# A change to a kernel

A Trainium2 kernel in raw Bass. Each change is traced through the code before it is run; then its result is given, and at the end why.

## The inputs

From the reference program:

~~~python
D_MODEL = 1024
BATCH = 1
SEQ = 256
DEPTH = 2
GRID_W = 64
N_HEADS = 16
HEAD_DIM = D_MODEL // N_HEADS
MAX_WIN_ROWS = 8
WIN_COLS = 16
COL_QBLOCK = 16
COL_BAND = COL_QBLOCK + WIN_COLS
NEG_INF = -1e30
CONV_WIDTH = 3
PEER_HEADS = 8
PEER_N_KEYS = 128
PEER_N_EXPERTS = PEER_N_KEYS * PEER_N_KEYS
PEER_TOPK = 16
PEER_KEY_DIM = 256
PEER_HALF_DIM = PEER_KEY_DIM // 2
PEER_TOK_CHUNK = 128
N_MIXERS = 2
RMS_EPS = 1e-6
HEAD_DIM_2 = 64
ROPE_THETA = 10000.0
NORM_EPS = 1e-6
Q_BLOCK = 128
NEG_INF_2 = -1e30
FORCE_SELECT = 1e9
NSA_HEADS = 8
NSA_KV_GROUPS = 2
NSA_HEADS_PER_GROUP = NSA_HEADS // NSA_KV_GROUPS
NSA_CMP_LEN = 32
NSA_CMP_STRIDE = 16
NSA_SEL_LEN = 64
NSA_SEL_TOPK = 16
NSA_WINDOW = 512
NSA_BRANCHES = 3
MOBA_HEADS = 8
MOBA_BLOCK = 256
MOBA_TOPK = 3
MEM_LEN = 256
MEM_HEADS = 4
RET_HEADS = 4
RET_QK_DIM = D_MODEL // RET_HEADS
RET_V_DIM = 2 * D_MODEL // RET_HEADS
RET_CHUNK = 128
NSA_Q_W = NSA_HEADS * HEAD_DIM_2
NSA_KV_W = NSA_KV_GROUPS * HEAD_DIM_2
def setup_inputs(seed=0):
    out = dict(first_inputs(seed))
    for name, value in second_inputs(seed + 1).items():
        if name != "x":
            out[name + "_2"] = value
    return out
def setup_inputs(seed=0):
    import zlib
    import numpy as np
    out = dict(_drawn_inputs(seed))
    spreads = {}
    factors = {'norm_ffn': 4.047,
     'l0_norm_g_2': 8.0,
     'l0_nsa_gate_b_2': 8.0,
     'l0_cmp_pe_k_2': 8.0,
     'l0_cmp_pe_v_2': 3.538,
     'l1_norm_g_2': 2.773,
     'l1_w_mem_kv_2': 3.07,
     'mem_norm_g_2': 8.0,
     'final_norm_g_2': 2.791}
    for name, (base, spread) in spreads.items():
        noise = np.random.default_rng([zlib.crc32(name.encode()), seed]).standard_normal(out[name].shape)
        drawn = base * np.exp(spread * noise) if base else spread * noise
        out[name] = jnp.asarray(drawn.astype(out[name].dtype))
    for name, factor in factors.items():
        out[name] = (out[name] * factor).astype(out[name].dtype)
    return out
~~~

## The kernel

This version passes the check below. Parts that the changes do not touch are left out, as marked.

~~~python
import math
from contextlib import ExitStack
import numpy as np
import concourse.bass as bass
from concourse import mybir
F32 = mybir.dt.float32
F32R = mybir.dt.float32r
BF16 = mybir.dt.bfloat16
U32 = mybir.dt.uint32
I32 = mybir.dt.int32
ALU = mybir.AluOpType
ACT = mybir.ActivationFunctionType
AX = mybir.AxisListType.X
P = 128
SEQ, D = 256, 1024
TT = SEQ // P
KT = D // P
CHUNK = 512
# ... lines 19 to 22 left out
NA_HEADS, HEAD = 16, 64
PEER_HEADS, N_KEYS, TOPK = 8, 128, 16
HP = 2 * PEER_HEADS
HK = PEER_HEADS * TOPK
NSA_HEADS, NSA_GROUPS = 8, 2
CMP_LEN, CMP_STRIDE = 32, 16
N_CMP = (SEQ - CMP_LEN) // CMP_STRIDE + 1
MOBA_HEADS, MEM_HEADS = 8, 4
RET_HEADS, RET_QK, RET_V = 4, 256, 512
# ... lines 32 to 47 left out
ARENA = 32768
L_QT, L_KT, L_V, L_BIAS, L_O, L_OT = 0, 2048, 4096, 6144, 14336, 16384
P_LOW = 16384
P_QT, P_SC, P_KEYS, P_TOP = P_LOW, P_LOW + 4096, P_LOW + 8192, P_LOW + 10240
# ... lines 52 to 58 left out
O_PROJ, O_ROPED, O_T = 0, 13312, 17408
O_DECAY = 22016
O_YT = O_ROPED
UNIT = 1024
# ... lines 63 to 75 stand in the diff
        self.at = {}
        self.bank, self.turn, self.own = [], [], []
        self.filled, self.told = [0] * 8, [0] * 8
        self.next = {ring: 0 for ring in self.RINGS}
    def add(self, name, count=1, own=True, ring="all"):
        for _ in range(count):
            b = self.RINGS[ring][self.next[ring] % len(self.RINGS[ring])]
            self.next[ring] += 1
            self.at.setdefault(name, []).append(len(self.bank))
# ... lines 85 to 135 left out
def build(nc, d, out):
    ctx = ExitStack()
    with ctx:
# ... lines 139 to 141 left out
        def sem(name):
            if name not in sems:
                sems[name] = ctx.enter_context(nc.semaphore(name))
            return sems[name]
        place_at = [(nc.sbuf_base + 63) // 64 * 64]
        def place(name, shape, dt=F32, at=None):
            size = math.prod(shape[1:]) * (2 if dt == BF16 else 4)
            if at is None:
                at = place_at[0]
                place_at[0] += (size + 63) // 64 * 64
            place_of[name] = at
            return nc.alloc_sbuf_tensor_at(name, list(shape), dt, offset=at)
        place_of = {}
        resid = place("resid", [P, TT, D])
        xh, xl = place("xh", [P, KT, SEQ], F32R), place("xl", [P, KT, SEQ], F32R)
# ... lines 157 to 163 stand in the diff
        iota = place("iota", [P, TOPK])
        convw = place("convw", [P, KT, 3])
        pos_i = place("pos_i", [P, TT], I32)
        gate_b = place("gate_b", [P, 24])
        pe_k = place("pe_k", [P, CMP_LEN])
        pe_v = place("pe_v", [P, CMP_LEN])
        w2k = place("w2k", [P, 2, HEAD])
        w2v = place("w2v", [P, HEAD])
        ret_stats = place("ret_stats", [P, RET_HEADS * TT, 2])
        bn = place("bn", [P, 6])
        assert place_at[0] <= nc.sbuf_usable_end, (place_at[0], nc.sbuf_usable_end)
        def parts(name, words, tiles):
            size = tiles * SEQ
            return [place(f"{name}_{p}", [P, tiles, SEQ], F32R, place_of["arena"] + 4 * (words + k * size))
                    for k, p in enumerate("hl")]
        na_out = parts("na_out", L_OT, KT)
        conv_out = parts("conv_out", C_YT, KT)
        mem_in_T = parts("mem_in", E_T, KT)
        ev_out = parts("ev_out", E_YT, EVEN_OUT // P)
# ... lines 183 to 198 stand in the diff
        def view(off, *shape):
            n = math.prod(shape)
            names = "abcd"[:len(shape)]
            v = arena[:, off:off + n]
# ... lines 203 to 206 left out
        def aux_view(off, *shape):
            n = math.prod(shape)
            names = "abcd"[:len(shape)]
            v = aux[:, off:off + n]
# ... lines 211 to 217 left out
        def weight(name, w, cols, order=None):
            first_unit[name], chunk_end[name] = len(units), []
            for c in order or range(-(-cols // CHUNK)):
                c0 = c * CHUNK
# ... lines 222 to 274 left out
        def bank(j):
            return banks[J.bank[j]]
        filled = [sem(f"bank{b}_filled") for b in range(8)]
        read = [sem(f"bank{b}_read") for b in range(8)]
        def wait_filled(eng, j):
            if j in unit_of:
                eng.wait_ge(units_used, unit_of[j])
# ... lines 282 to 289 left out
        const_loaded = sem("const_loaded")
        N_CONST = 12
        norm_loaded = sem("identity_and_gains_loaded")
        x_loaded = sem("x_loaded")
        landed = [sem(f"raw{s}_landed") for s in range(RAW)]
        hi_ready, lo_ready = sem("unit_high_ready"), sem("unit_low_ready")
        units_used = sem("units_used")
        x_whole, x_high, x_low = sem("x_whole"), sem("x_high"), sem("x_low")
        extra_loaded = {n: sem(f"{n}_loaded") for n in ("bias", "keys", "cmpw", "decay", "gain", "mem", "masks", "lanes")}
        residual_ready = sem("residual_ready")
        RES = {n: i + 1 for i, n in enumerate(("wo", "peer0", "conv", "peer1", "between", "even", "odd"))}
        dve_step, act_step = sem("dve_step"), sem("act_step")
        squared, scale_ready = sem("norm_squared"), sem("norm_scale_ready")
        exponent = sem("exponent_set")
        summed, row_scale = sem("norm_summed"), sem("norm_row_scale")
        ret_shifted = sem("ret_variance_shifted")
        ret_var, ret_scale = sem("ret_variance"), sem("ret_scale")
# ... lines 307 to 314 stand in the diff
        roped = sem("roped")
        cmp_ready, cmp_exp_in, cmp_exp = sem("cmp_ready"), sem("cmp_exp_in"), sem("cmp_exp")
        tables = sem("rope_tables")
        stored_out = sem("output_stored")
        nsa_gate = sem("nsa_gate")
        silu_done = sem("silu_done")
        ret_ready = sem("ret_scores_ready")
        conv_ready = sem("conv_ready")
        final_ready = sem("final_ready")
        gate_in = sem("gate_in")
        angle_ready = sem("angle_ready")
        def unit_wait(base, i):
            return i * 4 + base
# ... lines 328 to 346 left out
        acts = view(0, N_KEYS, SEQ)
# ... lines 348 to 354 left out
        def half(t, h, a, b):
# ... lines 356 to 416 left out
        w1 = {"k": view(E_W1K, CMP_LEN, HEAD), "v": view(E_W1V, CMP_LEN, HEAD)}
# ... lines 418 to 430 left out
        def _(sp):
            for t in range(TT):
                sp.dma_start(resid[:, t, :], d["x"][t * P:(t + 1) * P, :]).then_inc(x_loaded, 16)
            def load(n):
                src, kts, cols = units[n]
# ... lines 436 to 440 left out
            while n < len(units):
# ... lines 442 to 446 left out
                for name in ("w_upT", "w_down"):
                    with sp.Fori(0, N_KEYS // RAW) as i:
                        for k in range(RAW):
                            sp.wait_ge(lo_ready, unit_wait(n + k - RAW + 1, i))
# ... lines 451 to 459 left out
        def _(pool):
# ... lines 461 to 487 left out
            def dump(name):
                if DEBUG:
                    pool.wait_ge(residual_ready, 4 * RES[name])
                    pool.dma_start(d["dbg"][RES[name] - 1], resid[:]).then_inc(sem("dbg"), 16)
            for layer, done in enumerate(("wo", "conv")):
                row_scales()
                pool.dma_start(view(P_KEYS, HP, N_KEYS), d["keysT"][layer])\
                    .then_inc(extra_loaded["keys"], 16)
                pool.wait_ge(x_low, XG[f"norm_peer{layer}"] + 4)
                pool.dma_start(lanes[:], d["c_lanes"].partition_broadcast(P)).then_inc(extra_loaded["lanes"], 16)
                dump(done)
                if layer == 1:
                    pool.wait_ge(units_used, first_unit["down1"] + HALF)
# ... lines 501 to 507 stand in the diff
                dump(("peer0", "peer1")[layer])
            pool.dma_start(inv_freq, d["c_inv_freq"].partition_broadcast(P)).then_inc(extra_loaded["masks"], 16)
            pool.dma_start(causal, d["c_causal"]).then_inc(extra_loaded["masks"], 16)
            pool.dma_start(cmp_mask, d["c_cmp_mask"]).then_inc(extra_loaded["masks"], 16)
            row_scales()
            for kv in "kv":
                for g in range(NSA_GROUPS):
                    pool.dma_start(w1[kv][g * HEAD:(g + 1) * HEAD], d[f"w1_{kv}"])\
# ... lines 516 to 530 left out
        def _(pe):
            at = [0]
# ... lines 533 to 539 left out
            def done(ins, j):
                ins.then_inc(filled[J.bank[j]], 1)
# ... lines 542 to 556 left out
            def project(name, forms, lhs, tiles=KT, k=0, after=lambda u: None, ready=None):
                for form in forms:
                    js = [take(name, k), take(name, k + 1)]
                    k += 2
                    for k0 in range(0, tiles, UKT):
                        n = unit[0]
                        cols = units[n][2]
# ... lines 564 to 566 left out
                        for part in range(2):
                            pe.wait_ge((hi_ready, lo_ready)[part], n + 1)
                            for kk in range(UKT):
                                kt = k0 + kk
                                for xp in range(2 - part):
# ... lines 572 to 574 left out
                                    for b in range(2):
# ... lines 576 to 578 left out
                                        elif form == "T" or b == 0:
                                            for m in range(2):
                                                c0 = (2 * b + m) * P
# ... lines 582 to 590 left out
                        last.then_inc(units_used, 1)
# ... lines 592 to 624 left out
            def peer(layer):
                project(f"query{layer}", "TTTT", x_in, ready=norm_parts(f"peer{layer}"))
                qT = view(P_QT, HP, SEQ)
                keys = view(P_KEYS, HP, N_KEYS)
                pe.wait_ge(extra_loaded["keys"], 16 * (layer + 1))
                for k in range(8):
# ... lines 631 to 634 left out
                    for i in range(4):
                        last = pe.matmul(bank(j)[:, i * P:(i + 1) * P], lhsT=qT[:, 4 * q + i, t * P:(t + 1) * P],
                                         rhs=keys[:, 4 * q + i, :], start=True, stop=True)
                    done(last, j)
# ... lines 639 to 645 stand in the diff
                    if t >= 2 or not isinstance(i, int):
                        pe.wait_ge(gelu_done, unit_wait(N_KEYS * layer + t - 1, i))
                    for part in range(2):
                        pe.wait_ge((hi_ready, lo_ready)[part], unit_wait(n + 1, i))
                        for k in range(KT):
                            for xp in range(2 - part):
                                last = pe.matmul(banks[b][:, 0:SEQ], lhsT=w[part][:, k, :], rhs=x_in[xp][:, k, :],
                                                 start=(k == 0 and part == 0 and xp == 0), stop=(k == KT - 1 and part == 1))
                    last.then_inc(units_used, 1)
                def down(t, i=0, start=False, stop=False):
                    n = d0 + t
                    g = [x[:, t % SPLIT, :] for x in (gh, gl)]
                    for part in range(2):
                        pe.wait_ge((hi_ready, lo_ready)[part], unit_wait(n + 1, i))
                        w = (wh, wl)[part][:, n % SPLIT, :]
                        for gp in range(2 - part):
                            if part == 0:
                                pe.wait_ge((g_high, g_low)[gp], unit_wait(N_KEYS * layer + t + 1, i))
                            for m in range(TT):
                                for h in range(2):
                                    last = pe.matmul(banks[4 + 2 * m + h][:, :], lhsT=g[gp][:, m * P:(m + 1) * P],
# ... lines 667 to 718 stand in the diff
                            down(k, i)
                    norm("mem", view(0, TT, D))
                with pe.Fori((3 * HALF // 8) if layer else HALF // 4, N_KEYS // 4 - 1) as i:
                    for k in range(4):
                        down(k, i)
                for t in range(N_KEYS - 4, N_KEYS):
                    down(t, stop=(t == N_KEYS - 1))
                unit[0] += 2 * N_KEYS
            def even_steps(c, u):
                for kind, k in EVEN_PLAN.get((c, u), ()):
# ... lines 729 to 758 left out
                    elif kind == "cmp_S":
# ... lines 760 to 763 left out
                        for hh in range(4):
                            h = 2 * hh + k
                            for t in range(TT):
                                c0 = (hh * TT + t) * 16
# ... lines 768 to 870 left out
        def _(act):
            def step(ins):
                ins.then_inc(act_step, 1)
                act.wait_ge(act_step, count("act"))
# ... lines 875 to 879 left out
            def high(n, i=0):
                kts, cols = (1, UNIT) if units[n] is None else units[n][1:]
                act.wait_ge(landed[n % RAW], i * 16 + 16 * (n // RAW + 1))
                if n >= SPLIT:
                    act.wait_ge(units_used, unit_wait(n - SPLIT + 1, i))
                act.activation(wh[:, n % SPLIT, 0:kts * cols], raw[:, n % RAW, 0:kts * cols], ACT.Copy)\
                    .then_inc(hi_ready, 1)
# ... lines 887 to 890 left out
            def split_x(name, dst, count_=4, whole=None):
                for g in range(count_):
                    n = XG[name] + g
                    if whole is None:
                        j = J.of(name, g)
                        wait_filled(act, j)
                        act.activation(dst[0][:, 2 * g:2 * g + 2, :].rearrange("p a b -> p (a b)"), bank(j)[:, :],
                                       ACT.Copy).then_inc(x_high, 1)
                    else:
                        act.wait_ge(x_whole, whole(g)[0])
                        act.activation(whole(g)[1], whole(g)[2], ACT.Copy).then_inc(x_high, 1)
# ... lines 902 to 916 left out
            def attention(name, order, heads, base, some=None):
                for kind, a in order if some is None else [order[k] for k in some]:
                    n, family = base + a, heads[a][0]
                    if kind == "S":
                        act.wait_ge(scores_shifted, n + 1)
                        for t in range(TT):
                            row = s_buf[:, n % 3, t, 0:key_tiles(family, t) * P]
                            ins = act.activation(row, row, ACT.Exp,
# ... lines 925 to 928 left out
                        ins.then_inc(weights_ready, 1)
# ... lines 930 to 933 left out
            def peer(layer):
# ... lines 935 to 939 left out
                sc = view(P_SC, TT, HP, N_KEYS)
# ... lines 941 to 943 left out
                u0, d0 = first_unit[f"up{layer}"], first_unit[f"down{layer}"]
                assert issued[0] == u0 + SPLIT
                def gelu(t, i=0):
                    act.wait_ge(units_used, unit_wait(u0 + t + 1, i))
                    dst = acts[:, bass.ds(i * 4 + t, 1), :].rearrange("p a b -> p (a b)")
                    act.activation(dst, banks[t % 2][:, 0:SEQ], ACT.Gelu).then_inc(gelu_done, 1)
                def tiles(t0, t1):
                    with act.Fori(0, (t1 - t0) // 4) as i:
# ... lines 952 to 979 stand in the diff
                            high(d0 + k, i)
                            gated_high(k, i)
                    for t in range(t1 - (t1 - t0) % 4, t1):
# ... lines 983 to 991 stand in the diff
                    gated_tiles(MEM_SPLIT, N_KEYS)
                issued[0] = d0 + N_KEYS
                if layer == 1:
                    highs(first_unit["mem0"])
            def even_steps(c, u):
                for kind, k in EVEN_PLAN.get((c, u), ()):
# ... lines 998 to 1000 left out
                    elif kind == "hid":
# ... lines 1002 to 1099 left out
        def _(dve):
            def step(ins):
                ins.then_inc(dve_step, 1)
                dve.wait_ge(dve_step, count("dve"))
            def tell(ins, s, n):
                ins.then_inc(s, 1)
                dve.wait_ge(s, n)
            def read_out(ins, j):
                ins.then_inc(read[J.bank[j]], 1)
                wait_read(dve, j)
            tt, ts, stt = dve.tensor_tensor, dve.tensor_scalar, dve.scalar_tensor_tensor
            issued = [0]
            def low(n, i=0):
                kts, cols = (1, UNIT) if units[n] is None else units[n][1:]
                dve.wait_ge(hi_ready, unit_wait(n + 1, i))
                tt(wl[:, n % SPLIT, 0:kts * cols], raw[:, n % RAW, 0:kts * cols],
                   wh[:, n % SPLIT, 0:kts * cols].bitcast(F32), ALU.subtract).then_inc(lo_ready, 1)
# ... lines 1117 to 1184 left out
            def attention(name, order, heads, base, mask, scale, finish, some=None):
                for kind, a in order if some is None else [order[k] for k in some]:
                    n = base + a
                    if kind == "S":
# ... lines 1189 to 1193 left out
                        if heads[a][0] in CAUSAL:
                            for t in range(TT):
                                w = key_tiles(heads[a][0], t) * P
                                ins = stt(s[:, t, 0:w], bank(j)[:, t * SEQ:t * SEQ + w], scale, m[:, t, 0:w],
                                          ALU.mult, ALU.add)
                            read_out(ins, j)
                            for t in range(TT):
                                w = key_tiles(heads[a][0], t) * P
                                ins = dve.tensor_reduce(top[:, t:t + 1], s[:, t, 0:w], AX, ALU.max, negate=True)
# ... lines 1203 to 1211 left out
                    elif kind == "O":
# ... lines 1213 to 1218 left out
            def peer(layer):
                u0, d0 = first_unit[f"up{layer}"], first_unit[f"down{layer}"]
                lows(u0)
                sc = view(P_SC, TT, HP, N_KEYS)
# ... lines 1223 to 1229 stand in the diff
                at = P_TOP + TT * 3 * HK
                off = [at]
                def scratch(*shape):
                    v = view(off[0], *shape)
                    off[0] += math.prod(shape)
                    return v
                sv = scratch(HP, TOPK)
                si = scratch(HP, TOPK)
                si_f = scratch(HP, TOPK)
                rest = scratch(N_KEYS)
                cand = scratch(PEER_HEADS, CANDS)
                rest2 = scratch(CANDS)
                best = scratch(PEER_HEADS, TOPK)
                pos_u = scratch(PEER_HEADS, TOPK)
                part = scratch(5, HK)
# ... lines 1245 to 1252 stand in the diff
                    pstep(dve.match_replace(tmp, values[:, 0:8], src, LOWEST))
                    pstep(dve.max(values[:, 8:16], tmp))
                    pstep(dve.max_index(index[:, 8:16].bitcast(U32), values[:, 8:16], tmp))
                def pstep(ins, columns=HK):
                    step(ins)
                    between(columns)
                wait_read(dve, J.of(f"scores{layer}", 7))
                for t in range(TT):
# ... lines 1261 to 1277 left out
                    for i, (n, op) in enumerate(((4, ALU.logical_shift_right), (2, ALU.logical_shift_right),
                                                 (NARROW - 1, ALU.bitwise_and), (TOPK - NARROW, ALU.bitwise_and),
                                                 (0, ALU.logical_shift_right))):
                        pstep(ts(part[:, i].bitcast(U32), pu, n, None, op))
                    pstep(dve.tensor_copy(part_f, part.bitcast(U32)), 5 * HK)
                    pstep(stt(part_f[:, 0], part_f[:, 1], float(WIDE * TOPK // NARROW - WIDE), part_f[:, 0],
                              ALU.subtract, ALU.max))
                    pstep(stt(part_f[:, 3], part_f[:, 4], float(WIDE * TOPK), part_f[:, 3], ALU.is_lt, ALU.mult))
                    pstep(tt(part_f[:, 1], part_f[:, 2], part_f[:, 3], ALU.add))
                    sih = si_f.rearrange("p (h s) k -> p h s k", s=2)
                    for i in range(2):
                        a = part_f[:, i].rearrange("p (h k) -> p h k", k=TOPK).unsqueeze(3)\
                            .to_broadcast([P, PEER_HEADS, TOPK, TOPK])
                        lane = iota[:, 0:TOPK].unsqueeze(1).unsqueeze(1).to_broadcast([P, PEER_HEADS, TOPK, TOPK])
                        pstep(tt(pick, a, lane, ALU.is_equal), HK * TOPK)
                        pstep(tt(pick, pick, sih[:, :, i].unsqueeze(2).to_broadcast([P, PEER_HEADS, TOPK, TOPK]), ALU.mult),
# ... lines 1294 to 1305 stand in the diff
                    step(dve.reciprocal(red, red))
                    tell(tt(g, g, red.unsqueeze(2).to_broadcast([P, PEER_HEADS, TOPK]), ALU.mult), top_ready, 4 * layer + 2 + t + 1)
                for t in range(TT):
# ... lines 1309 to 1397 stand in the diff
                            low(d0 + k, i)
                            gated_low(k, i)
                    for t in range(t1 - (t1 - t0) % 4, t1):
# ... lines 1401 to 1409 stand in the diff
                    gated_tiles(MEM_SPLIT, N_KEYS)
                issued[0] = d0 + N_KEYS
                if layer == 1:
                    lows(first_unit["mem0"])
                dve.wait_ge(units_used, d0 + N_KEYS)
                for c in range(2):
                    for t in range(TT):
                        r = resid[:, t, c * CHUNK:(c + 1) * CHUNK]
                        updated(tt(r, banks[4 + 2 * t + c][:, :], r, ALU.add))
# ... lines 1419 to 1429 left out
            def na_finish(a, j, r):
                for t in range(TT):
                    ins = ts(na_o[:, t, a * HEAD:(a + 1) * HEAD], bank(j)[:, t * HEAD:(t + 1) * HEAD], r[:, t:t + 1],
# ... lines 1433 to 1520 left out
            def even_steps(c, u):
                for kind, k in EVEN_PLAN.get((c, u), ()):
# ... lines 1523 to 1557 left out
                    elif kind == "kvc":
# ... lines 1559 to 1561 left out
                        for i in range(4):
                            ins = dve.tensor_copy(vbd[32 * i:32 * i + 32, k, i, :], bank(j)[32 * i:32 * i + 32, 64:64 + HEAD])
# ... lines 1564 to 1566 left out
                    elif kind == "cmp_S":
# ... lines 1568 to 1572 left out
                        for t in range(TT):
                            ins = stt(cmp_s[:, t, k:8:2, 0:N_CMP], src[:, :, t, 0:N_CMP], HEAD ** -0.5,
# ... lines 1575 to 1603 left out
            def ev_finish(a, j, r):
# ... lines 1605 to 1610 left out
                for t in range(TT):
                    o = bank(j)[:, t * HEAD:(t + 1) * HEAD]
                    if name in ("nsa_s", "nsa_w"):
                        dst = nsa_o[:, t, h * HEAD:(h + 1) * HEAD]
                        ins = stt(dst, o, r[:, t:t + 1], dst, ALU.mult, ALU.add)
                    else:
                        z = EVEN["mz" if name == "moba" else "ez"] + h * HEAD
                        dst = ev_proj[:, t, z:z + HEAD]
                        ins = stt(dst, o, r[:, t:t + 1], dst, ALU.mult, ALU.mult)
# ... lines 1620 to 1631 left out
            def om_finish(a, j, r):
                if a == 0:
                    dve.wait_ge(silu_done, 4)
                for t in range(TT):
                    z = ODD["ez"] + a * HEAD
                    dst = od_proj[:, t, z:z + HEAD]
                    ins = stt(dst, bank(j)[:, t * HEAD:(t + 1) * HEAD], r[:, t:t + 1], dst, ALU.mult, ALU.mult)
                read_out(ins, j)
            def odd_steps(c, u):
                for kind, k in ODD_PLAN.get((c, u), ()):
# ... lines 1642 to 1648 left out
                    elif kind == "ret_S":
# ... lines 1650 to 1657 left out
                        ins = stt(ret_buf[:, k % 2, 2], bank(j)[:, SEQ:SEQ + P], RET_QK ** -0.5, decay[:, k, 0:P],
# ... lines 1659 to 1698 left out
def constants():
    q, k = np.arange(SEQ)[:, None], np.arange(SEQ)[None, :]
    causal = np.where(k <= q, 0.0, NEG).reshape(TT, P, SEQ).transpose(1, 0, 2)
    n = np.arange(16)[None, :]
    seen = (n * CMP_STRIDE + CMP_LEN - 1 <= q) & (n < N_CMP)
    cmp_mask = np.stack([np.where(seen, 0.0, NEG), seen * 1.0]).reshape(2, TT, P, 16).transpose(2, 0, 1, 3)
    f = np.float32
    inv = np.concatenate([f(1) / f(10000.0) ** (np.arange(0, 64, 2, dtype=f) / f(64)),
                          f(1) / f(10000.0) ** np.linspace(0, 1, RET_ROPE, dtype=f)])
    log_g = np.log(f(1) - f(2) ** (f(-5) - np.arange(RET_HEADS, dtype=f))).astype(f)
    dist = (k[0][None, :] - np.arange(P)[:, None]).astype(f)
    decay = np.where(dist[:, None] >= 0, np.exp(np.maximum(dist, 0)[:, None] * log_g[None, :, None]), 0)
# ... lines 1711 to 1717 stand in the diff
    from concourse.bass_utils import run_bass_kernel_spmd as _run
    i = {name: np.asarray(a) for name, a in inputs.items()}
    gains = np.stack([i["norm_mix"][0], i["norm_ffn"][0], i["norm_mix"][1], i["norm_ffn"][1],
                      i["mem_norm_g_2"], i["l0_norm_g_2"], i["l1_norm_g_2"]])
    arrays = {
        "x": i["x"][0], "mem": i["mem_2"][0],
        "positions": i["positions_2"].reshape(TT, P).T,
        "gains": gains.reshape(len(NORMS), KT, P).transpose(2, 0, 1),
# ... lines 1726 to 1729 left out
        "conv_w": i["conv_w_conv"][0].reshape(3, KT, P).transpose(2, 1, 0),
        "peer_w_query": i["peer_w_query"],
        "keysT": i["peer_sub_keys"].reshape(2, HP, N_KEYS, P).transpose(0, 3, 1, 2),
        "w_upT": i["peer_w_up"].reshape(2 * N_KEYS, N_KEYS, KT, P).transpose(0, 3, 2, 1).reshape(2 * N_KEYS, P, KT * N_KEYS),
        "w_down": i["peer_w_down"].reshape(2 * N_KEYS, N_KEYS, D),
        "l0_w_in_2": i["l0_w_in_2"], "l0_w_out_2": i["l0_w_out_2"], "l0_w_mem_kv_2": i["l0_w_mem_kv_2"],
        "l1_w_in_2": i["l1_w_in_2"], "l1_w_out_2": i["l1_w_out_2"], "l1_w_mem_kv_2": i["l1_w_mem_kv_2"],
        "gate_b": i["l0_nsa_gate_b_2"],
        "pe_k": np.concatenate([i["l0_cmp_pe_k_2"].T] * 2), "pe_v": np.concatenate([i["l0_cmp_pe_v_2"].T] * 2),
        "w1_k": i["l0_cmp_w1_k_2"].transpose(1, 0, 2), "w1_v": i["l0_cmp_w1_v_2"].transpose(1, 0, 2),
# ... lines 1740 to 1746 stand in the diff
        fed[f"in_{name}"] = a
        d[name] = nc.dram_tensor(f"in_{name}", a.shape, mybir.dt.from_np(a.dtype), kind="ExternalInput").ap()
    out = nc.dram_tensor("out_rows", (SEQ, D), F32, kind="ExternalOutput").ap()
    if DEBUG:
        d["dbg"] = nc.dram_tensor("dbg", (7, P, TT, D), F32, kind="ExternalOutput").ap()
    build(nc, d, out)
    r = _run(nc, [fed], core_ids=[0])
    return r.results[0]["out_rows"].reshape(1, SEQ, D)
~~~

## The check

Each version is built for the chip and then run in the instruction-level simulator with its race detector on. The run must end, and the outputs must be finite and agree with the reference within bounds. A version can fail by a data race, a semaphore race, a deadlock, NaN or inf, wrong values, a read of memory that it has not written, or a refusal by the build. The simulator fills memory that was never written with NaN and refuses most reads of bytes that still belong to an earlier tile. The race detector takes semaphore waits and drains, with what follows from them, as order. Queue order serves between TensorE's matmuls and transposes, except in the row-tile case below; on another engine it does not order a compute instruction's write after an earlier compute instruction's read, whatever the distance. It also counts as data races, when nothing orders them, two engines on one PSUM bank and 32-partition quadrant, reads included; two matmuls from different row tiles of one tiling mode into one bank and quadrant; and two Pool instructions in which different Q7 cores both read or both write the same 16 partitions, the cores being counted from each operand's start partition. A wait on an engine's compute instruction covers its earlier compute instructions. Most reads of SBUF or PSUM bytes last written under another tensor's name are refused, padding included.

## Change 1, to the kernel above

~~~diff
--- before.py
+++ after.py
@@ -63,13 +63,21 @@
 UKT = 2
 RAW, SPLIT = 4, 2
 HALF = N_KEYS // 2
-GROUP = 8
+QUAD = 4
+QUADS = SEQ // QUAD
+RING = 4
+FIRST, SLOTS = 72, 54
 WIDE, NARROW = 4, 4
 CANDS = WIDE * TOPK + (TOPK - WIDE) * NARROW
 MEM_SQUARES, MEM_SPLIT = HALF + 16, HALF + 34
 STEP_COLUMNS, LOW_EVERY = 110, 1050
-LEAD = 8
 DEBUG = False
+def quads_in(k):
+    return [q for q in range(QUADS) if q * SLOTS // QUADS == k]
+def tiles_before(q):
+    return FIRST + q * SLOTS // QUADS + 1
+def quads_before(t):
+    return sum(tiles_before(q) <= t for q in range(QUADS))
 class Jobs:
     RINGS = {"all": range(8), "projection": range(4), "other": range(4, 8)}
     def __init__(self):
@@ -157,7 +165,7 @@
         raw = place("raw", [P, RAW, UNIT])
         wh, wl = place("wh", [P, SPLIT, UNIT], F32R), place("wl", [P, SPLIT, UNIT], F32R)
         arena = place("arena", [P, ARENA])
-        aux = place("aux", [P, 5248])
+        aux = place("aux", [P, 6976])
         ident = place("ident", [P, P])
         gains = place("gains", [P, len(NORMS), KT])
         small = place("small", [P, 64])
@@ -183,16 +191,16 @@
         od_out = parts("od_out", O_YT, ODD_OUT // P)
         x_in = [xh, xl]
         at = place_of["aux"]
-        lanes = place("lanes", [P, N_KEYS, GROUP], BF16, at)
-        at += 2 * N_KEYS * GROUP
-        choice = place("choice", [P, 5, SEQ], BF16, at)
-        at += 2 * 5 * SEQ
-        second = place("second", [P, 2, N_KEYS, GROUP], BF16, at)
-        at += 2 * 2 * N_KEYS * GROUP
-        first_eq = place("first_eq", [P, 2, HALF, GROUP], BF16, at)
-        at += 2 * 2 * HALF * GROUP
-        first = place("first", [P, 2, 3, HALF, GROUP], BF16, at)
-        at += 2 * 2 * 3 * HALF * GROUP
+        lanes = place("lanes", [P, N_KEYS], BF16, at)
+        at += 2 * N_KEYS
+        choice = place("choice", [P, 5, SEQ], F32, at)
+        at += 4 * 5 * SEQ
+        second = place("second", [P, RING, QUAD, N_KEYS], BF16, at)
+        at += 2 * RING * QUAD * N_KEYS
+        first = place("first", [P, RING, QUAD, 3, N_KEYS], BF16, at)
+        at += 2 * RING * QUAD * 3 * N_KEYS
+        late = place("late", [P, 2, SEQ], F32, at)
+        at += 4 * 2 * SEQ
         gh, gl = (place(n, [P, SPLIT, SEQ], F32R, at + k * 4 * SPLIT * SEQ) for k, n in enumerate(("gh", "gl")))
         assert at + 8 * SPLIT * SEQ <= place_of["ident"]
         banks = [ctx.enter_context(nc.psum_tensor(f"bank{b}", [P, 512], F32)) for b in range(8)]
@@ -307,8 +315,9 @@
         scores_shifted, weights_ready = sem("scores_shifted"), sem("weights_ready")
         top_ready, top_exp = sem("top_ready"), sem("top_exp")
         top_split = sem("choices_split")
-        eq_ready, onehots = sem("first_keys_compared"), sem("onehots_ready")
+        onehots = sem("onehots_ready")
         products, weighted = sem("router_products"), sem("experts_weighted")
+        held, late_weighted = sem("router_weights_held"), sem("late_experts_weighted")
         gelu_done = sem("gelu_done")
         g_high, g_low = sem("gated_high"), sem("gated_low")
         y_ready = sem("gated_y_ready")
@@ -501,7 +510,7 @@
                     for t in range(TT):
                         pool.dma_start(view(0, TT, D)[:, t, :], d["mem"][t * P:(t + 1) * P, :])\
                             .then_inc(extra_loaded["mem"], 16)
-                    pool.wait_ge(weighted, 128 * (layer + 1))
+                    pool.wait_ge(weighted, QUADS * (layer + 1))
                     pool.dma_start(gain_bc, d["norm_final"].partition_broadcast(P)).then_inc(extra_loaded["gain"], 16)
                     row_scales()
                 row_scales()
@@ -639,7 +648,7 @@
                 u0, d0 = first_unit[f"up{layer}"], first_unit[f"down{layer}"]
                 for j in range(at[0] - 8, at[0]):
                     wait_read(pe, j)
-                g0, q0 = 64 * layer, 128 * layer
+                q0 = QUADS * layer
                 def up(t, i=0):
                     n, b = u0 + t, t % 2
                     w = [x[:, n % SPLIT, :].rearrange("p (k e) -> p k e", k=KT) for x in (wh, wl)]
@@ -667,52 +676,44 @@
                                                      rhs=w[:, h * 512:(h + 1) * 512],
                                                      start=start and part == 0 and gp == 0, stop=stop and part == 1)
                     last.then_inc(units_used, 1)
-                def router(half, q, i=0):
-                    s, c0 = q // 2 % 2, q % 2 * 4
-                    pe.wait_ge(onehots, i * 2 + (g0 + 32 * half + q // 2 + 1))
-                    if half or q >= 2 or not isinstance(i, int):
-                        pe.wait_ge(weighted, unit_wait(q0 + 64 * half + q - 1, i))
-                    for c in range(4):
+                def router(q):
+                    pe.wait_ge(onehots, q0 + q + 1)
+                    if q >= 2:
+                        pe.wait_ge(weighted, q0 + q - 1)
+                    for c in range(QUAD):
                         for p in range(3):
-                            last = pe.matmul(banks[2 + q % 2][:, c * HALF:(c + 1) * HALF],
-                                             lhsT=second[:, s, :, c0 + c], rhs=first[:, s, p, :, c0 + c],
+                            last = pe.matmul(banks[2 + q % 2][:, c * N_KEYS:(c + 1) * N_KEYS],
+                                             lhsT=second[:, q % RING, c, :], rhs=first[:, q % RING, c, p, :],
                                              start=(p == 0), stop=(p == 2))
                     last.then_inc(products, 1)
                 for t in range(2):
                     up(t)
-                with pe.Fori(0, (HALF - 4) // 4) as i:
+                with pe.Fori(0, (FIRST - 12) // 4) as i:
                     for t in range(2, 6):
                         up(t, i)
-                for t in range(HALF - 2, HALF + LEAD - 2):
+                for t in range(FIRST - 10, FIRST - 2):
                     up(t)
                 for t in range(TT):
                     j = take(f"idxT{layer}", t)
                     if t == 0:
-                        pe.wait_ge(gelu_done, N_KEYS * layer + HALF + LEAD - 2)
+                        pe.wait_ge(gelu_done, N_KEYS * layer + FIRST - 2)
                     pe.wait_ge(top_ready, 4 * layer + 2 + t + 1)
                     for i in range(3):
                         last = pe.transpose(bank(j)[:, i * P:(i + 1) * P], top_out(t, i), ident[:])
                     done(last, j)
                 for t in range(TT):
                     wait_read(pe, J.of(f"idxT{layer}", t))
-                for t in range(HALF + LEAD - 2, HALF + LEAD):
+                for t in range(FIRST - 2, FIRST):
                     up(t)
-                for k in range(4):
-                    up(HALF + LEAD + k)
-                    router(0, k)
-                with pe.Fori(1, (HALF - LEAD) // 4) as i:
-                    for k in range(4):
-                        up(HALF + LEAD + k, i)
-                        router(0, k, i)
-                for q in range(HALF - LEAD, HALF):
-                    router(0, q)
+                for k in range(N_KEYS - FIRST):
+                    up(FIRST + k)
+                    for q in quads_in(k):
+                        router(q)
                 for k in range(4):
                     down(k, start=(k == 0))
-                    router(1, k)
                 with pe.Fori(1, HALF // 4) as i:
                     for k in range(4):
                         down(k, i)
-                        router(1, k, i)
                 if layer == 1:
                     with pe.Fori(HALF // 4, 3 * HALF // 8) as i:
                         for k in range(4):
@@ -952,28 +953,44 @@
                         for k in range(4):
                             gelu(t0 + k, i)
                             high(u0 + t0 + k + SPLIT, i)
-                tiles(0, HALF + LEAD - 4)
+                tiles(0, FIRST - 4)
                 for t in range(TT):
                     act.wait_ge(top_ready, 4 * layer + t + 1)
                     g = top_out(t, 2)
                     act.activation(g, g, ACT.Exp).then_inc(top_exp, 1)
-                tiles(HALF + LEAD - 4, N_KEYS)
+                tiles(FIRST - 4, FIRST)
+                q0, late0 = QUADS * layer, (N_KEYS - FIRST - 1) * layer
+                def late_gelu(t):
+                    n = QUAD * quads_before(t)
+                    act.wait_ge(units_used, u0 + t + 1)
+                    if t >= FIRST + 3:
+                        act.wait_ge(late_weighted, late0 + t - FIRST - 2)
+                    if n:
+                        ins = act.activation(late[:, t % 2, 0:n], banks[t % 2][:, 0:n], ACT.Gelu)
+                    if n < SEQ:
+                        ins = act.activation(acts[:, t, n:SEQ], banks[t % 2][:, n:SEQ], ACT.Gelu)
+                    ins.then_inc(gelu_done, 1)
+                def hold(q):
+                    n = tiles_before(q)
+                    act.wait_ge(products, q0 + q + 1)
+                    act.activation(acts[:, n:N_KEYS, q * QUAD:(q + 1) * QUAD],
+                                   banks[2 + q % 2].rearrange("p (c i) -> p i c", c=QUAD)[:, n:N_KEYS, :], ACT.Copy)\
+                        .then_inc(held, 1)
                 def gated_high(t, i=0):
                     if t >= SPLIT or not isinstance(i, int):
                         act.wait_ge(units_used, unit_wait(d0 + t - SPLIT + 1, i))
                     src = acts[:, bass.ds(i * 4 + t, 1), :].rearrange("p a b -> p (a b)")
                     act.activation(gh[:, t % SPLIT, :], src, ACT.Copy).then_inc(g_high, 1)
-                act.wait_ge(weighted, 128 * layer + 64)
-                for t in range(SPLIT):
-                    gated_high(t)
-                with act.Fori(0, HALF // 4 - 1) as i:
-                    for k in range(2, 6):
-                        high(d0 + k, i)
-                        gated_high(k, i)
-                for t in range(HALF - 2, HALF):
-                    high(d0 + t)
-                    gated_high(t)
-                act.wait_ge(weighted, 128 * layer + 128)
+                for k in range(N_KEYS - FIRST):
+                    late_gelu(FIRST + k)
+                    if FIRST + k == N_KEYS - 2:
+                        act.wait_ge(weighted, q0 + QUADS)
+                        gated_high(0)
+                    high(u0 + FIRST + k + SPLIT)
+                    for q in quads_in(k):
+                        hold(q)
+                gated_high(1)
+                act.wait_ge(late_weighted, late0 + N_KEYS - FIRST - 1)
                 def gated_tiles(t0, t1):
                     with act.Fori(0, (t1 - t0) // 4) as i:
                         for k in range(t0, t0 + 4):
@@ -983,9 +1000,9 @@
                         high(d0 + t)
                         gated_high(t)
                 if layer == 0:
-                    gated_tiles(HALF, N_KEYS)
+                    gated_tiles(SPLIT, N_KEYS)
                 else:
-                    gated_tiles(HALF, MEM_SQUARES)
+                    gated_tiles(SPLIT, MEM_SQUARES)
                     norm(view(0, TT, D), lambda p: act.wait_ge(extra_loaded["mem"], 16 * TT))
                     gated_tiles(MEM_SQUARES, MEM_SPLIT)
                     norm_split("mem", mem_in_T)
@@ -1223,7 +1240,7 @@
                 done, tile = [0], [SPLIT]
                 def between(columns):
                     done[0] += columns + STEP_COLUMNS
-                    if done[0] >= LOW_EVERY and tile[0] < HALF + LEAD - 4:
+                    if done[0] >= LOW_EVERY and tile[0] < FIRST - 4:
                         low(u0 + tile[0])
                         tile[0] += 1
                         done[0] = 0
@@ -1245,8 +1262,8 @@
                 part_f = scratch(5, HK)
                 pick = view(P_KEYS, PEER_HEADS, TOPK, TOPK)
                 red = scratch(PEER_HEADS)
-                small_w = scratch(1, P)
-                assert off[0] <= ARENA
+                assert off[0] + P // 2 <= ARENA
+                rounded = place(f"rounded{layer}", [P, P], BF16, place_of["arena"] + 4 * off[0])
                 def top16(values, index, src, tmp):
                     pstep(dve.max(values[:, 0:8], src))
                     pstep(dve.max_index(index[:, 0:8].bitcast(U32), values[:, 0:8], src))
@@ -1294,12 +1311,12 @@
                               HK * TOPK)
                         pstep(dve.tensor_reduce(top_out(t, i).rearrange("p (h k) -> p h k", k=TOPK), pick, AX, ALU.add),
                               HK * TOPK)
-                while tile[0] < HALF + LEAD - 4:
+                while tile[0] < FIRST - 4:
                     low(u0 + tile[0])
                     tile[0] += 1
                 for t in range(TT):
                     n = TT * layer + t
-                    low(u0 + HALF + LEAD - 4 + t)
+                    low(u0 + FIRST - 4 + t)
                     g = top_out(t, 2).rearrange("p (h k) -> p h k", k=TOPK)
                     dve.wait_ge(top_exp, n + 1)
                     step(dve.tensor_reduce(red, g, AX, ALU.add))
@@ -1309,89 +1326,59 @@
                     j = J.of(f"idxT{layer}", t)
                     wait_filled(dve, j)
                     cols = slice(t * P, (t + 1) * P)
-                    w_rest = small_w[:, 0, :]
-                    step(dve.tensor_copy(choice[:, 0:2, cols], bank(j)[:, 0:2 * P].rearrange("p (a b) -> p a b", a=2)))
-                    step(dve.tensor_copy(choice[:, 2, cols], bank(j)[:, 2 * P:3 * P]))
-                    read_out(tt(w_rest, bank(j)[:, 2 * P:3 * P], choice[:, 2, cols], ALU.subtract), j)
-                    step(dve.tensor_copy(choice[:, 3, cols], w_rest))
-                    step(tt(choice[:, 4, cols], w_rest, choice[:, 3, cols], ALU.subtract))
+                    w, w1, w2 = (choice[:, k, cols] for k in (2, 3, 4))
+                    step(dve.tensor_copy(choice[:, 0:3, cols], bank(j)[:, 0:3 * P].rearrange("p (a b) -> p a b", a=3)))
+                    step(dve.tensor_copy(rounded[:], w))
+                    step(tt(w1, w, rounded[:], ALU.subtract))
+                    step(dve.tensor_copy(rounded[:], w1))
+                    read_out(tt(w2, w1, rounded[:], ALU.subtract), j)
                 dve.wait_ge(extra_loaded["lanes"], 16 * (layer + 1))
-                g0, q0 = 64 * layer, 128 * layer
-                def over(k, rows, c0):
-                    return choice[:, k, c0].unsqueeze(1).to_broadcast([P, rows, GROUP])
-                def build_keys(half, g, i=0):
-                    s, c0 = g % 2, bass.ds(i * (2 * GROUP) + g * GROUP, GROUP)
-                    number = g0 + 32 * half + g
-                    if half or g >= 2 or not isinstance(i, int):
-                        dve.wait_ge(products, i * 4 + (q0 + 64 * half + 2 * g - 2))
-                    tt(first_eq[:, s], lanes[:, half * HALF:(half + 1) * HALF, :], over(0, HALF, c0), ALU.is_equal)\
-                        .then_inc(eq_ready, 1)
-                    tt(second[:, s], lanes[:], over(1, N_KEYS, c0), ALU.is_equal)
-                def build_weights(half, g, i=0):
-                    s, c0 = g % 2, bass.ds(i * (2 * GROUP) + g * GROUP, GROUP)
-                    dve.wait_ge(eq_ready, i * 2 + (g0 + 32 * half + g + 1))
-                    for p in range(3):
-                        last = tt(first[:, s, p], first_eq[:, s], over(2 + p, HALF, c0), ALU.mult)
+                q0 = QUADS * layer
+                def build(q):
+                    s = q % RING
+                    if q >= RING:
+                        dve.wait_ge(products, q0 + q - RING + 1)
+                    for c in range(QUAD):
+                        c0 = q * QUAD + c
+                        ts(second[:, s, c, :], lanes[:], choice[:, 1, c0:c0 + 1], None, ALU.is_equal)
+                        for p in range(3):
+                            last = ts(first[:, s, c, p, :], lanes[:], choice[:, 0, c0:c0 + 1],
+                                      choice[:, 2 + p, c0:c0 + 1], ALU.is_equal, ALU.mult)
                     last.then_inc(onehots, 1)
-                def weigh(half, q, i=0):
-                    dve.wait_ge(products, unit_wait(q0 + 64 * half + q + 1, i))
-                    a = acts[:, half * HALF:(half + 1) * HALF, bass.ds(i * 16 + q * 4, 4)]
-                    tt(a, banks[2 + q % 2][:, 0:4 * HALF].rearrange("p (c i) -> p i c", c=4), a, ALU.mult)\
+                def weigh(q):
+                    n = tiles_before(q)
+                    dve.wait_ge(held, q0 + q + 1)
+                    dve.wait_ge(gelu_done, N_KEYS * layer + n)
+                    a = acts[:, 0:n, q * QUAD:(q + 1) * QUAD]
+                    tt(a, banks[2 + q % 2].rearrange("p (c i) -> p i c", c=QUAD)[:, 0:n, :], a, ALU.mult)\
                         .then_inc(weighted, 1)
+                def late_weigh(t):
+                    n = QUAD * quads_before(t)
+                    dve.wait_ge(gelu_done, N_KEYS * layer + t + 1)
+                    dve.wait_ge(held, q0 + quads_before(t))
+                    a = acts[:, t, 0:n]
+                    tt(a, late[:, t % 2, 0:n], a, ALU.mult).then_inc(late_weighted, 1)
                 def gated_low(t, i=0):
                     dve.wait_ge(g_high, unit_wait(N_KEYS * layer + t + 1, i))
                     src = acts[:, bass.ds(i * 4 + t, 1), :].rearrange("p a b -> p (a b)")
                     tt(gl[:, t % SPLIT, :], src, gh[:, t % SPLIT, :].bitcast(F32), ALU.subtract).then_inc(g_low, 1)
-                dve.wait_ge(gelu_done, N_KEYS * layer + HALF)
-                low(u0 + HALF + LEAD - 2)
-                build_keys(0, 0)
-                low(u0 + HALF + LEAD - 1)
-                build_weights(0, 0)
-                low(u0 + HALF + LEAD)
-                build_keys(0, 1)
-                build_weights(0, 1)
-                def weigh_and_build(half, k, i, ahead):
-                    ahead(k, i)
-                    weigh(half, k, i)
-                    if k % 2:
-                        build_keys(half, 2 + k // 2, i)
-                    elif k:
-                        build_weights(half, 2, i)
-                    elif not isinstance(i, int) or i:
-                        build_weights(half, 1, i)
-                def low_up(k, i):
-                    low(u0 + HALF + LEAD + 1 + k, i)
-                def low_down(k, i):
-                    low(d0 + 1 + k, i)
-                    gated_low(1 + k, i)
-                for k in range(4):
-                    weigh_and_build(0, k, 0, low_up)
-                with dve.Fori(1, (HALF - LEAD) // 4) as i:
-                    for k in range(4):
-                        weigh_and_build(0, k, i, low_up)
-                for i in range((HALF - LEAD) // 4, HALF // 4 - 1):
-                    for k in range(4):
-                        weigh_and_build(0, k, i, lambda k, i: None)
-                build_weights(0, HALF // 2 - 1)
-                for q in range(HALF - 4, HALF):
-                    weigh(0, q)
-                dve.wait_ge(gelu_done, N_KEYS * (layer + 1))
+                low(u0 + FIRST - 2)
+                build(0)
+                low(u0 + FIRST - 1)
+                for q in quads_in(0)[1:]:
+                    build(q)
+                low(u0 + FIRST)
+                for k in range(N_KEYS - FIRST):
+                    for q in quads_in(k + 1):
+                        build(q)
+                    low(u0 + FIRST + k + 1)
+                    if k:
+                        for q in quads_in(k - 1):
+                            weigh(q)
+                        if k > 1:
+                            late_weigh(FIRST + k - 1)
                 gated_low(0)
-                build_keys(1, 0)
-                low_down(0, 0)
-                build_weights(1, 0)
-                build_keys(1, 1)
-                build_weights(1, 1)
-                for k in range(4):
-                    weigh_and_build(1, k, 0, lambda k, i: low_down(k + 1, i))
-                with dve.Fori(1, HALF // 4 - 1) as i:
-                    for k in range(4):
-                        weigh_and_build(1, k, i, lambda k, i: low_down(k + 1, i))
-                build_weights(1, HALF // 2 - 1)
-                for k in range(HALF - 4, HALF):
-                    if k < HALF - 2:
-                        low_down(k + 1, 0)
-                    weigh(1, k)
+                late_weigh(N_KEYS - 1)
                 def gated_tiles(t0, t1):
                     with dve.Fori(0, (t1 - t0) // 4) as i:
                         for k in range(t0, t0 + 4):
@@ -1401,9 +1388,9 @@
                         low(d0 + t)
                         gated_low(t)
                 if layer == 0:
-                    gated_tiles(HALF, N_KEYS)
+                    gated_tiles(1, N_KEYS)
                 else:
-                    gated_tiles(HALF, MEM_SQUARES)
+                    gated_tiles(1, MEM_SQUARES)
                     norm_scale("mem")
                     gated_tiles(MEM_SQUARES, MEM_SPLIT)
                     norm_parts("mem", dst=mem_in_T)
@@ -1711,7 +1698,7 @@
     c = {"c_ident": np.eye(P), "c_iota": np.arange(TOPK), "c_causal": causal, "c_cmp_mask": cmp_mask,
          "c_inv_freq": inv, "c_decay": decay}
     c = {name: np.ascontiguousarray(a, dtype=f) for name, a in c.items()}
-    c["c_lanes"] = np.repeat(np.arange(N_KEYS), GROUP).reshape(N_KEYS, GROUP).astype(mybir.dt.np(BF16))
+    c["c_lanes"] = np.arange(N_KEYS).astype(mybir.dt.np(BF16))
     return c
 def kernel(**inputs):
     import concourse.bacc as _bacc
@@ -1740,7 +1727,7 @@
         "w2_k": i["l0_cmp_w2_k_2"], "w2_v": i["l0_cmp_w2_v_2"],
         **constants(),
     }
-    nc = _bacc.Bacc("TRN2", target_bir_lowering=False, num_devices=1)
+    nc = _bacc.Bacc("TRN2", target_bir_lowering=False, num_devices=1, dynamic_dma_scratch_size=8192)
     d, fed = {}, {}
     for name, a in arrays.items():
         a = np.ascontiguousarray(a)
~~~

### Trace

1. Hunks in order.
- Constants: GROUP and LEAD go; QUAD=4, QUADS=64, RING=4, FIRST=72, SLOTS=54 and three helper functions arrive.
- `aux` grows from 5248 to 6976 words. `lanes`, `choice`, `second`, `first` are reshaped, `first_eq` goes, `late` is new, gh/gl move.
- Semaphores: `eq_ready` goes; `held`, `late_weighted` arrive.
- Pool waits `weighted` at QUADS*(layer+1).
- PE: `router(q)` on banks 2 and 3, a static loop over the last 56 up tiles, no router among the downs.
- ACT: `late_gelu`, `hold`, gated tiles from 2.
- DVE: `rounded`, fp32 `choice`, `build`, `weigh`, `late_weigh`, gated tiles from 1.
- `c_lanes` is 1-D; the DMA scratch becomes 8192.

2. Does aux fit its parts? lanes 256 B, choice 5120, second 2·4·4·128 = 4096, first 12288, late 2048, gh+gl 4096. The sum is 27904 = 6976·4, so the assert holds with equality. SBUF grows by 6912 B while the scratch is set to 8192; against the 16 KiB carveout that frees 8192 B, so the growth is covered. The printed Pool DMAs have contiguous rows.

3. Schedule numbers. `q*54//64` gives q=0,1→0, 2→1, 3→2, 4→3, 5→4, …, 61→51, 62→52, 63→53. No slot holds three, and double slots are not adjacent. tiles_before runs 73…126; quads_before(72)=0, (73)=2, (126)=(127)=64.

4. Is every acts element formed exactly once? For tile t and quad q with tiles_before(q) ≤ t, `hold` writes the router weight to acts, `late_gelu` puts the gelu in `late`, and `late_weigh` multiplies. Otherwise `late_gelu` (or `gelu`) writes acts[t] at columns n:SEQ, and `weigh` multiplies rows 0:n. The two sets are disjoint and complete.

5. Weight split. choice[2]=w, choice[3]=w−bf16(w), choice[4]=w1−bf16(w1). `ts(... is_equal, mult)` rounds each into bf16 `first`, giving the same three parts as before. Lanes up to 127 are exact in bf16. The pointer scalars are both fp32 and in SBUF, with one tensor input. Each rewrite of `rounded` follows a `step` wait, and the last read of it in each tile is covered by the wait in `read_out`. The bank's only read is the first copy, before `read_out`.

6. Does `rounded` fit, and is it read under another name? Scratch starts at 26624+768=27392; the arrays add 256·3+128+896+112+128+128+640+640+8=3448 (taking part_f as part), giving 30840; plus 64 this is below 32768. Those bytes lie in acts tile 120. They are rewritten under the arena's name, by `hold` for columns below n and by gelu for the rest, before any read of tile 120.

7. Can `hold(0)`, writing tiles 73..127, hit live scratch or top_out? It waits `products` q0+1; router(0) waits `onehots`, which DVE raises after all choice steps. The transposes precede the router on PE. All earlier readers are covered, ACT's own Exp through top_exp.

8. PSUM banks 2/3. router(q) waits `weighted` ≥ q0+q−1, so weigh(q−2) is done; that one waited `held` q−1, so the ACT read is done too. `weigh` waits `held` q+1, so ACT and DVE do not meet in the bank. Four 128-column regions fill 512 columns; each group's start clears bits only after the previous region's group closed. For q=0,1 the idxT reads and the eight earlier jobs were awaited.

9. Banks 0/1: up(t) waits gelu_done ≥ t−1, and late_gelu raises it once, on its last activation. The count stays 128 per layer.

10. Trip k=0. DVE: low 70, build 0, low 71, build 1, low 72, build 2, low 73. PE: up(72), router 0, 1. ACT: gelu 72, high 74, hold 0, 1. Trip k=1: DVE builds 3, low 74, weigh 0 (gelu_done 73), weigh 1. PE: up(73) needs gelu_done 72; router(2) needs weighted 1. No cycle.

11. Middle trip k: router of the second quad in a double slot waits weigh(q−1), done in DVE trip k. Before it stand builds for slot k+1, waiting products of router(q−2), and low(73+k), whose high is in ACT trip k−1. late_gelu(72+k) waits late_weigh(70+k), in DVE trip k−1. That needs gelu from ACT trip k−2 and held quads of slots up to k−3. All look backward.

12. End. ACT k=53: high u0+127, hold(63). DVE k=54: low 127, weigh(63) with gelu_done 126 and held 64, late_weigh(125). ACT k=54: late_gelu(126) needs late_weighted 52, that is, tile 124 in DVE trip 53; then weighted 64, gated_high(0), high d0. DVE k=55: low d0, late_weigh(126). Then gated_low(0), late_weigh(127). ACT: late_gelu(127), high d0+1, gated_high(1), late_weighted 55. Count: tiles 73..127 are 55, matching late0. It closes without a deadlock.

13. Is `late` overwritten too early? Tile t reuses slot t%2 of t−2, whose count is t−74; the wait is t−FIRST−2 = t−74. Tiles 73 and 74 have no predecessor in their layer, and layer 0 ended with all 55 awaited.

14. Ring of `first`/`second`: build(q) waits products q−3, meaning router(q−4) has completed. Layer 1 follows DVE's wait on units_used d0+N_KEYS.

15. Removed waits. DVE's gelu_done HALF is replaced by the wait inside each `weigh`. ACT's `weighted` waits are replaced by the one before gated_high(0). down(0) waits g_high, so banks 2/3 are free for the mem norm later. The `eq_ready` wait went with its buffer: `first` is now made from `lanes`, so no DVE read of a DVE result remains there.

16. Gated tiles. ACT (2,128): 31 trips cover 2..125, then 126, 127. DVE (1,128): 31 trips cover 1..124, then 125..127. Layer 1: ACT (2,80) 2..77, 78, 79; DVE (1,80) 1..76, 77..79. Highs through d0+1 and lows through d0 precede them, so no unit is skipped or doubled.

17. Pool's gain_bc load after `weighted` 64 per layer: its address is in left-out lines. Old aux space dead at that moment was words 0..4223; in the new layout those words lie in lanes, choice, second and first (up to 5440), all dead once weighted is complete. `late` begins at 5440, beyond them.

18. `banks[...]` is rearranged without a slice, a form whose handle support is not printed but which matches the usual call on tensors. The Trainium skill shows `tensor.rearrange(...)` without a slice, but not on a PSUM handle.

19. Weighing: no fault found. The riskiest new access is the shared read of banks 2/3 by `hold` and `weigh`, closed by `dve.wait_ge(held, q0 + q + 1)` and the router's `weighted` wait. What remains is unseen aux users and the scratch size. The forecast is a pass.

Verdict before the run: it passes the check (chance of passing: 82 in 100).

### Result

The version passed the check. It also gave the right result on a Trainium2 chip.

## Why change 1 passed

A near version failed with a data race:

~~~text
PsumBankConflict: PSUM bank conflict (core 0): DVE READ(bank2) and the earlier Activation READ(bank2) both use PSUM bank 2, partitions 0-31, and nothing orders them: the earlier instruction is Activation instruction #291 and engine DVE is only synchronized with Activation instructions through #290.
Prior Instruction I-13726 : ACT Activation wait:S[router_products]>=1 out=[dt.float32@arena_55_set+18688:[[32768, 128], [256, 55], [1, 4]]] in=[dt.float32@bank2_set+73:[[512, 128], [1, 55], [128, 4]], 0, 1, 0] func=ActivationFunctionType.Copy  update:S[router_weights_held]++1
[cut]
~~~

From that version to this one:

~~~diff
--- before.py
+++ after.py
@@ -681,5 +681,4 @@
                     if q >= 2:
                         pe.wait_ge(weighted, q0 + q - 1)
-                        pe.wait_ge(held, q0 + q - 1)
                     for c in range(QUAD):
                         for p in range(3):
@@ -1349,5 +1348,5 @@
                 def weigh(q):
                     n = tiles_before(q)
-                    dve.wait_ge(products, q0 + q + 1)
+                    dve.wait_ge(held, q0 + q + 1)
                     dve.wait_ge(gelu_done, N_KEYS * layer + n)
                     a = acts[:, 0:n, q * QUAD:(q + 1) * QUAD]
~~~

The riskiest place is banks 2 and 3. After each router quad, ACT's `hold` copies rows `n:N_KEYS` out of the bank and DVE's `weigh` reads rows `0:n` of the same bank. The columns differ, but the Trainium skill's PSUM page counts two engines on one bank and 32-partition quadrant as a collision, reads included. `dve.wait_ge(held, q0 + q + 1)` makes `weigh` start after `hold` has completed.

The near version waited there on `products`. Its message names an Activation Copy from `bank2_set+73`, 55 rows of 4, updating `router_weights_held`: that is `hold(0)`, with n = 73. The DVE side is likely `weigh(0)`. Its waits, `products` 1 and `gelu_done` 73, say nothing of `hold(0)`. DVE was ordered only through Activation #290, likely `high(u0 + 74)`, which the preceding `low(u0 + 74)` waits for; `hold(0)` is #291.

PE can lose its own `held` wait. `router(q)` needs `weighted` at q0+q−1, so `weigh(q−2)` has finished, and that one waited for `hold(q−2)`. Both readers are therefore done before the bank is rewritten.

The trace in hindsight. The forecast was right. Step 8 decided it, and step 19 named the same bank pair and wait. Step 11 is false: the router "waits weigh(q−1)", but `weighted` at q0+q−1 means weigh(q−2), which is the one done in DVE trip k. Its "waiting products of router(q−2)" is also off: build(q+1) waits q0+q−2, thus router(q−3). Step 15 is false in "no DVE read of a DVE result remains there": `build` reads `choice`, written by DVE and covered by the waits of `step` and `read_out`. The pass settles the unsliced bank rearrange of step 18 and that the smaller scratch of step 2 works; the 16 KiB default behind it was inferred. Step 17 guessed the address of `gain_bc`, which is left out.

To carry over. When a change lets ScalarE and VectorE each read part of one PSUM bank and quadrant, check that one engine's wait covers the other's completion, directly or through an engine that waited for it, and not merely the matmul that both read: disjoint columns do not separate them, and reads against reads count.
